# FFN RMSNorm factor by a ones-matmul with an in-place root, plus a start-up split of constant and input loads onto separate semaphores

A Trainium2 kernel in raw Bass, reviewed for correctness before it was run.

## The reference

~~~python
import math
import jax, jax.numpy as jnp
from jax import lax
import numpy as np
D_MODEL = 1024
BATCH = 1
SEQ = 512
DEPTH = 2
CHUNK = 64
N_HEADS_DN = 8
HEAD_DIM_DN = 128
KEY_WIDTH = N_HEADS_DN * HEAD_DIM_DN
SHORT_CONV = 4
CONV_CH = D_MODEL
DW_WIDTH = 31
D_FF = 2816
IN_COLS = 4 * KEY_WIDTH + 2 * N_HEADS_DN + 2 * CONV_CH + 2 * D_MODEL
EPS = 1e-6
kernel_name = 'hybrid_gdn_conformer_macaron_trunk'
def rmsnorm(x, w):
    xf = x.astype(jnp.float32)
    y = xf * lax.rsqrt(jnp.mean(xf * xf, axis=-1, keepdims=True) + EPS)
    return (y * w.astype(jnp.float32)).astype(x.dtype)
def l2norm(x):
    xf = x.astype(jnp.float32)
    return xf * lax.rsqrt(jnp.sum(xf * xf, axis=-1, keepdims=True) + EPS)
def swiglu(x, w_gate, w_up, w_down):
    return (jax.nn.silu(x @ w_gate) * (x @ w_up)) @ w_down
def causal_depthwise_conv(x, w):
    width = w.shape[0]
    return lax.conv_general_dilated(
        x, w[:, None, :].astype(x.dtype), window_strides=(1,),
        padding=[(width - 1, 0)], dimension_numbers=('NWC', 'WIO', 'NWC'),
        feature_group_count=x.shape[-1])
def gated_delta_chunked(q, k, v, g, beta):
    bsz, seq, heads, dk = q.shape
    dv = v.shape[-1]
    n_chunks = seq // CHUNK
    def to_chunks(t):
        return t.reshape(bsz, n_chunks, CHUNK, heads, -1).transpose(0, 3, 1, 2, 4)
    q, k, v = to_chunks(q), to_chunks(k), to_chunks(v)
    g = g.reshape(bsz, n_chunks, CHUNK, heads).transpose(0, 3, 1, 2)
    beta = beta.reshape(bsz, n_chunks, CHUNK, heads).transpose(0, 3, 1, 2)
    gc = jnp.cumsum(g, axis=-1)
    idx = jnp.arange(CHUNK)
    strict = idx[:, None] > idx[None, :]
    incl = idx[:, None] >= idx[None, :]
    diff = gc[..., :, None] - gc[..., None, :]
    decay_strict = jnp.exp(jnp.where(strict, diff, -jnp.inf))
    decay_incl = jnp.exp(jnp.where(incl, diff, -jnp.inf))
    kb = k * beta[..., None]
    m = jnp.einsum('bhnid,bhnjd->bhnij', kb, k) * decay_strict
    eye = jnp.eye(CHUNK, dtype=m.dtype)
    rhs = jnp.concatenate([v * beta[..., None], kb * jnp.exp(gc)[..., None]], axis=-1)
    sol = lax.linalg.triangular_solve(eye + m, rhs, left_side=True, lower=True)
    u, w = sol[..., :dv], sol[..., dv:]
    attn = jnp.einsum('bhnid,bhnjd->bhnij', q, k) * decay_incl
    g_last = gc[..., -1]
    qd = q * jnp.exp(gc)[..., None]
    kd = k * jnp.exp(g_last[..., None] - gc)[..., None]
    xs = tuple(jnp.moveaxis(t, 2, 0) for t in (u, w, qd, kd, attn, jnp.exp(g_last)))
    def step(state, inp):
        u_c, w_c, qd_c, kd_c, a_c, eg = inp
        v_new = u_c - jnp.einsum('bhck,bhkv->bhcv', w_c, state)
        o = jnp.einsum('bhck,bhkv->bhcv', qd_c, state) + jnp.einsum('bhij,bhjv->bhiv', a_c, v_new)
        state = state * eg[..., None, None] + jnp.einsum('bhck,bhcv->bhkv', kd_c, v_new)
        return state, o
    s0 = jnp.zeros((bsz, heads, dk, dv), jnp.float32)
    _, o = lax.scan(step, s0, xs)
    return o.transpose(1, 0, 3, 2, 4).reshape(bsz, seq, heads, dv)
def hybrid_mixer(h, w_in, qkv_conv_w, a_log, dt_bias, head_norm, w_a_out,
                 dw_conv_w, dw_conv_b, conv_norm, w_b_out, w_o):
    bsz, seq, _ = h.shape
    proj = h @ w_in
    bounds = np.cumsum([3 * KEY_WIDTH, KEY_WIDTH, N_HEADS_DN, N_HEADS_DN, 2 * CONV_CH]).tolist()
    qkv, g_out, a, b, glu, gates = jnp.split(proj, bounds, axis=-1)
    qkv = jax.nn.silu(causal_depthwise_conv(qkv, qkv_conv_w))
    q, k, v = jnp.split(qkv, 3, axis=-1)
    shp = (bsz, seq, N_HEADS_DN, HEAD_DIM_DN)
    q = l2norm(q.reshape(shp)) * (HEAD_DIM_DN ** -0.5)
    k = l2norm(k.reshape(shp))
    v = v.reshape(shp).astype(jnp.float32)
    beta = jax.nn.sigmoid(b.astype(jnp.float32))
    g = -jnp.exp(a_log.astype(jnp.float32)) * jax.nn.softplus(
        a.astype(jnp.float32) + dt_bias.astype(jnp.float32))
    o = gated_delta_chunked(q, k, v, g, beta)
    o = rmsnorm(o, head_norm) * jax.nn.silu(g_out.reshape(shp).astype(jnp.float32))
    y_a = o.reshape(bsz, seq, KEY_WIDTH).astype(h.dtype) @ w_a_out
    val, gt = jnp.split(glu, 2, axis=-1)
    c = val * jax.nn.sigmoid(gt)
    c = causal_depthwise_conv(c, dw_conv_w) + dw_conv_b
    c = jax.nn.silu(rmsnorm(c, conv_norm))
    y_b = c @ w_b_out
    gate_a, gate_b = jnp.split(gates, 2, axis=-1)
    merged = jax.nn.sigmoid(gate_a) * y_a + jax.nn.sigmoid(gate_b) * y_b
    return merged @ w_o
def setup_inputs(seed: int = 0) -> dict:
    key = jax.random.key(seed)
    ks = jax.random.split(key, 24)
    def nrm(k, shape, scale):
        return jax.random.normal(k, shape, jnp.float32) * scale
    def gain(k, shape):
        return 1.0 + 0.02 * jax.random.normal(k, shape, jnp.float32)
    dt = jnp.exp(jax.random.uniform(ks[9], (DEPTH, N_HEADS_DN), jnp.float32,
                                    minval=float(np.log(1e-3)), maxval=float(np.log(1e-1))))
    return {
        'x': nrm(ks[0], (BATCH, SEQ, D_MODEL), 1.0),
        'ffn1_norm': gain(ks[1], (DEPTH, D_MODEL)),
        'ffn1_w_gate': nrm(ks[2], (DEPTH, D_MODEL, D_FF), D_MODEL ** -0.5),
        'ffn1_w_up': nrm(ks[3], (DEPTH, D_MODEL, D_FF), D_MODEL ** -0.5),
        'ffn1_w_down': nrm(ks[4], (DEPTH, D_FF, D_MODEL), D_FF ** -0.5),
        'mix_norm': gain(ks[5], (DEPTH, D_MODEL)),
        'w_in': nrm(ks[6], (DEPTH, D_MODEL, IN_COLS), D_MODEL ** -0.5),
        'qkv_conv_w': nrm(ks[7], (DEPTH, SHORT_CONV, 3 * KEY_WIDTH), SHORT_CONV ** -0.5),
        'a_log': jnp.log(jax.random.uniform(ks[8], (DEPTH, N_HEADS_DN), jnp.float32,
                                            minval=1.0, maxval=16.0)),
        'dt_bias': dt + jnp.log(-jnp.expm1(-dt)),
        'head_norm': gain(ks[10], (DEPTH, HEAD_DIM_DN)),
        'w_a_out': nrm(ks[11], (DEPTH, KEY_WIDTH, D_MODEL), KEY_WIDTH ** -0.5),
        'dw_conv_w': nrm(ks[12], (DEPTH, DW_WIDTH, CONV_CH), DW_WIDTH ** -0.5),
        'dw_conv_b': nrm(ks[13], (DEPTH, CONV_CH), 0.02),
        'conv_norm': gain(ks[14], (DEPTH, CONV_CH)),
        'w_b_out': nrm(ks[15], (DEPTH, CONV_CH, D_MODEL), CONV_CH ** -0.5),
        'w_o': nrm(ks[16], (DEPTH, D_MODEL, D_MODEL), D_MODEL ** -0.5),
        'ffn2_norm': gain(ks[17], (DEPTH, D_MODEL)),
        'ffn2_w_gate': nrm(ks[18], (DEPTH, D_MODEL, D_FF), D_MODEL ** -0.5),
        'ffn2_w_up': nrm(ks[19], (DEPTH, D_MODEL, D_FF), D_MODEL ** -0.5),
        'ffn2_w_down': nrm(ks[20], (DEPTH, D_FF, D_MODEL), D_FF ** -0.5),
        'final_norm': gain(ks[21], (D_MODEL,)),
    }
def reference(x, ffn1_norm, ffn1_w_gate, ffn1_w_up, ffn1_w_down, mix_norm, w_in,
              qkv_conv_w, a_log, dt_bias, head_norm, w_a_out, dw_conv_w, dw_conv_b,
              conv_norm, w_b_out, w_o, ffn2_norm, ffn2_w_gate, ffn2_w_up, ffn2_w_down,
              final_norm):
    for l in range(DEPTH):
        x = x + 0.5 * swiglu(rmsnorm(x, ffn1_norm[l]), ffn1_w_gate[l], ffn1_w_up[l], ffn1_w_down[l])
        x = x + hybrid_mixer(rmsnorm(x, mix_norm[l]), w_in[l], qkv_conv_w[l], a_log[l], dt_bias[l],
                             head_norm[l], w_a_out[l], dw_conv_w[l], dw_conv_b[l], conv_norm[l],
                             w_b_out[l], w_o[l])
        x = x + 0.5 * swiglu(rmsnorm(x, ffn2_norm[l]), ffn2_w_gate[l], ffn2_w_up[l], ffn2_w_down[l])
    return rmsnorm(x, final_norm)
_drawn_inputs = setup_inputs
def setup_inputs(seed=0):
    import zlib
    import numpy as np
    out = dict(_drawn_inputs(seed))
    spreads = {}
    factors = {'ffn1_norm': 4.189,
     'mix_norm': 3.152,
     'head_norm': 24.451,
     'dw_conv_b': 11.435,
     'conv_norm': 36.358,
     'ffn2_norm': 15.62,
     'final_norm': 20.375}
    for name, (base, spread) in spreads.items():
        noise = np.random.default_rng([zlib.crc32(name.encode()), seed]).standard_normal(out[name].shape)
        drawn = base * np.exp(spread * noise) if base else spread * noise
        out[name] = __import__('jax').numpy.asarray(drawn.astype(out[name].dtype))
    for name, factor in factors.items():
        out[name] = (out[name] * factor).astype(out[name].dtype)
    return out
~~~

## The kernel before

This version passed the check below.

Parts that the change does not touch are left out, as marked.

~~~python
from contextlib import ExitStack
import numpy as np
import concourse.bass as bass
from concourse import mybir
from concourse.alu_op_type import AluOpType as ALU
P = 128
DEPTH, SEQ, D, FF, HEADS = 2, 512, 1024, 2816, 8
KT = D // P
FT = FF // P
NC = SEQ // P
TAPS, SC = 31, 4
EPS = 1e-6
SLOTS = 4
UNIT = KT * P
DSPLIT = [(0, 8), (8, 16), (16, 22)]
F32, F32R = mybir.dt.float32, mybir.dt.float32r
ACT = mybir.ActivationFunctionType
R_F1, R_D1, R_H, R_T, R_O, R_F2, R_D2, R_LAYER = 0, 11, 17, 29, 37, 39, 50, 56
V_F1, V_D1, V_T, V_O, V_F2, V_D2, V_LAYER = 0, 11, 17, 23, 25, 36, 42
G_LAYER = 14
PRE = 3
C_Q, C_K, C_V, C_G, C_AB, C_VAL, C_GT, C_GA, C_GB = 0, D, 2 * D, 3 * D, 4 * D, 4 * D + 16, 5 * D + 16, 6 * D + 16, 7 * D + 16
PR_DW, PR_B, PR_CN, PR_F1, PR_MIX, PR_F2, PR_QKV, PR_N = 0, 31, 32, 33, 34, 35, 36, 48
I_ID, I_INCL, I_STRICT, I_M1T, I_LV = 0, 1, 2, 3, 4
LEVELS = 6
AB_V, AB_G = 15, 13
HS_G, HS_GC, HS_NEG, HS_BETA, HS_KD, HS_GL, HS_N = 0, 1, 2, 3, 4, 5, 6
# ... lines 28 to 44 left out
PE_ORDER = "H H so H H gr H H kt sk fb kk H H kq H H vt H H H x2t H H y0 H H H H xy0 xt0".split()
# ... lines 46 to 50 left out
HALVES = 12
assert PE_ORDER.count("H") == 6 * HALVES, PE_ORDER.count("H")
PE_STEPS = [x for x in PE_ORDER if x not in ("H", "so", "fb")]
PE_TAIL = ["so", "fb"]
DVE_STEPS = ["hs", "gbc", "kT", "qT", "vT", "dmin", "skE", "rden", "bnk2", "NT", "m1", "x2T", "attnT"]
# ... lines 56 to 60 left out
DVE_TAIL = ["og", "vE", "fbc", "oF", "ohi", "olo"]
ACT_STEPS = ["thk", "thq", "thv", "ksq", "sgc", "decT", "eg", "kd", "X2", "vs", "qsq"]
POOL_STEPS = ["decs", "deci", "rk", "qd"]
ACT_DENSE = ["q_raw", "q_tap", "k_raw", "k_tap", "v_raw", "v_tap", "g_th", "val", "gt_th"]
DVE_DENSE = ["dcol", "q1", "q2", "q3", "k1", "k2", "k3", "v1", "v2", "v3", "sg", "craw"]
def trunk(nc, x, ffn1_norm, ffn1_w_gate, ffn1_w_up, ffn1_w_down, mix_norm, w_in, qkv_conv_w, a_log,
# ... lines 67 to 69 left out
    with ExitStack() as ctx:
# ... lines 71 to 92 left out
        fbc = sb("fbc", [NC, P])
        hf = [sb(f"hf{i}", [SEQ]) for i in range(2)]
        hnw = sb("hnw", [1])
        hnh = sb("hnh", [1])
        hb = [*hf, *sqb]
        arena = place[0]
        act_hi = sb("act_hi", [FT, SEQ], F32R)
        act_lo = sb("act_lo", [FT, SEQ], F32R)
        sg_f, a_f = hf, sqb
        ffn_end = place[0]
        place[0] = arena
        o_hi = sb("o_hi", [HEADS, SEQ], F32R)
        o_lo = sb("o_lo", [HEADS, SEQ], F32R)
# ... lines 106 to 119 left out
        S, R, VN = (sb(n, [P]) for n in ("S", "R", "VN"))
# ... lines 121 to 149 left out
        thA, thB, t0, t1 = hf[0], hf[1], sqb[0], sqb[1]
        csum, csq = hf[1], (hf[0], sqb[0])
        bank = [ctx.enter_context(nc.psum_tensor(f"bank{i}", [P, SEQ], F32)) for i in range(8)]
        def sem(name):
            return ctx.enter_context(nc.semaphore(name))
        const_in = sem("const_in")
        init = sem("init")
        raw_landed = [sem(f"raw_landed{s}") for s in range(SLOTS)]
        hi_done = sem("hi_done")
        lo_v = sem("lo_v")
        lo_g = sem("lo_g")
        used = sem("used")
        xt_done = sem("xt_done")
# ... lines 163 to 172 left out
        hlo_g = sem("hlo_g")
        hlo_v = sem("hlo_v")
        silu_done = sem("silu_done")
        gs_done = sem("gs_done")
        ub_done = sem("ub_done")
        hx_done = sem("hx_done")
        rinv_done = sem("rinv_done")
        prod_done = sem("prod_done")
        acthi_done = sem("acthi_done")
        actlo_done = sem("actlo_done")
        par_in = sem("par_in")
        par_t = sem("par_t")
        par_done = sem("par_done")
        wab_in = sem("wab_in")
        abhi_done = sem("abhi_done")
        ablo_done = sem("ablo_done")
        ab_pe = sem("ab_pe")
        ab_v = sem("ab_v")
        ab_a = sem("ab_a")
        taps = sem("taps")
# ... lines 193 to 224 left out
        X_TILES = 8 + 24 * DEPTH
        def chunked(t):
            return t[:, :].rearrange("p (c i) -> p c i", c=NC)
        def each_chunk(i):
            return cst[:, i:i + 1, :].broadcast_to([P, NC, P])
        def spread(cols):
            return cols.rearrange("p (c o) -> p c o", o=1).broadcast_to([P, NC, P])
        @block.sync
        def _(sp):
            sp.dma_start(cst[:, :, :], consts).then_inc(const_in, 16)
            for k in range(NC):
                sp.dma_start(raw[k][:, :], x[0, k * P:(k + 1) * P, :]).then_inc(const_in, 16)
            w_in_v = w_in.rearrange("l (k p) c -> l p k c", p=P)
            def unit(Rd, own, mine, c, src, kts=KT):
                if mine is not None:
                    sp.wait_ge(mine, own * 4 + (c + 1))
                dst = raw[c % SLOTS][:, 0:kts * P].rearrange("p (k c) -> p k c", k=kts)
                sp.dma_start(dst, src).then_inc(raw_landed[c % SLOTS], 16)
            def ffn_units(l, w_gate, w_up, w_down, r_f, v_f, r_d, v_d):
                wg, wu, wd = (w.rearrange("l (k p) c -> l p k c", p=P) for w in (w_gate, w_up, w_down))
# ... lines 245 to 248 left out
                with sp.Fori(0, 2) as i:
                    for c in range(12):
                        a, b = DSPLIT[c % 3]
                        src = wd[l, :, a:b, ds(i * 512 + (c // 3) * P, P)]
                        unit(l * R_LAYER + i * 3 + r_d, l * V_LAYER + i * 3 + v_d, lo_v, c, src, b - a)
            sp.wait_ge(init, 4)
            with sp.Fori(0, DEPTH) as l:
                sp.wait_ge(par_t, l + 1)
                sp.dma_start(prow[PR_DW:PR_DW + TAPS, :], dw_conv_w[l]).then_inc(par_in, 16)
                for row, v in ((PR_B, dw_conv_b), (PR_CN, conv_norm), (PR_F1, ffn1_norm), (PR_MIX, mix_norm), (PR_F2, ffn2_norm)):
                    sp.dma_start(prow[row:row + 1, :], v[ds(l, 1), :]).then_inc(par_in, 16)
                for t in range(SC):
                    sp.dma_start(prow[PR_QKV + 3 * t:PR_QKV + 3 * t + 3, :],
                                 qkv_conv_w[l, t].rearrange("(q c) -> q c", q=3)).then_inc(par_in, 16)
                sp.wait_ge(xt_done, NC)
                ffn_units(l, ffn1_w_gate, ffn1_w_up, ffn1_w_down, R_F1, V_F1, R_D1, V_D1)
                sp.wait_ge(lo_v, l * (V_LAYER * 4) + (V_T * 4 + SLOTS))
                head_cols = (C_Q, C_K, C_V, C_G, C_VAL, C_GT)
                def head_units(hd, Rd, G, c0, ts=range(6), every=False):
                    for t in ts:
                        unit(Rd, G, lo_g if every or c0 + t >= SLOTS else None, c0 + t, w_in_v[l, :, :, ds(hd * P + head_cols[t], P)])
                head_units(0, l * R_LAYER + R_H, l * G_LAYER, 0, range(SLOTS))
                sp.wait_ge(x_upd, l * 24 + 16)
                sp.dma_start(wab_raw[:, :, :], w_in_v[l, :, :, C_AB:C_AB + 16]).then_inc(wab_in, 16)
                sp.dma_start(alb[:, 0, :], a_log[ds(l, 1), :].broadcast_to([P, HEADS])).then_inc(wab_in, 16)
                sp.dma_start(alb[:, 1, :], dt_bias[ds(l, 1), :].broadcast_to([P, HEADS])).then_inc(wab_in, 16)
                sp.dma_start(hnw[:, :], head_norm[l].rearrange("(p o) -> p o", o=1)).then_inc(wab_in, 16)
                head_units(0, l * R_LAYER + R_H, l * G_LAYER, 0, range(SLOTS, 6))
                head_units(1, l * R_LAYER + R_H, l * G_LAYER, 6)
# ... lines 278 to 295 left out
                ffn_units(l, ffn2_w_gate, ffn2_w_up, ffn2_w_down, R_F2, V_F2, R_D2, V_D2)
            sp.wait_ge(par_t, DEPTH + 1)
            sp.dma_start(prow[:, :], final_norm.rearrange("(o c) -> o c", o=1).broadcast_to([P, D])).then_inc(par_in, 16)
            for c in range(NC):
                for half in range(2):
                    sp.wait_ge(fin_y, 2 * c + half + 1)
                    sp.dma_start(out[0, c * P:(c + 1) * P, half * 512:half * 512 + 512],
                                 raw[c][:, half * 512:half * 512 + 512]).then_inc(stored, 16)
            sp.wait_ge(stored, 16 * 2 * NC)
        @block.tensor
        def _(pe):
            def mm(o, a, b, start=True, stop=True, **kw):
                return nc.tensor.matmul(o, a, b, start=start, stop=stop, **kw)
            def three(bk, slot, kk, a_hi, a_lo, k, first, last, only=None):
                w = slice(kk * P, kk * P + P)
                r = None
# ... lines 312 to 314 left out
                return r
            def norm_stats(rn):
                pe.wait_ge(ssq_done, rn * 6 + 6)
                pe.wait_ge(sq_done, rn * 8 + 8)
                for c in range(NC):
                    mm(bank[6][:, c:c + 1], ssq[:, c * P:c * P + P], ones[:, 0:1], stop=False)
                    m = mm(bank[6][:, c:c + 1], sqb[(KT - 1) % 2][:, c * P:c * P + P], ones[:, 0:1], start=False)
                m.then_inc(stat, 1)
            def norm_spread(nf):
                pe.wait_ge(fbc_done, nf + 1)
                for c in range(NC):
                    m = mm(bank[7][:, c * P:c * P + P], fbc[:, c, :], ident)
                m.then_inc(bc, 1)
            def ffn(l, w, r_f, v_f, r_d, v_d, nrm_i, nf, base_upd):
                def unit(i, c, first=False):
                    pe.wait_ge(lo_v, l * (V_LAYER * 4) + i * 4 + (v_f * 4 + c + 1 + SLOTS))
                    pe.wait_ge((gs_done, ub_done)[c % 2], l * (2 * FT) + i * 2 + (w * FT + c // 2 + 1))
                    for k in range(KT):
                        if first:
                            pe.wait_ge(hx_done, l * 16 + (w * 8 + k + 1))
                        m = three(c, c, k, h_hi, h_lo, k, k == 0, k == KT - 1)
                    m.then_inc(used, 1)
                for c in range(4):
                    unit(0, c, c == 0)
                    if c == 0:
                        norm_stats(l * 3 + nrm_i)
                    if c == 1:
                        norm_spread(nf)
                with pe.Fori(0, FT // 2 - 1) as i:
                    for c in range(4):
                        unit(i + 1, c)
                with pe.Fori(0, 2) as i:
                    for j in range(4):
                        pe.wait_ge(x_upd, l * 24 + i * 4 + (base_upd + j - 1))
                        for q in range(3):
                            c = 3 * j + q
                            pe.wait_ge(lo_v, l * (V_LAYER * 4) + i * 12 + (v_d * 4 + c + 1 + SLOTS))
                            a, b = DSPLIT[q]
                            for k in range(a, b):
                                if j == 0:
                                    pe.wait_ge(actlo_done, l * (2 * FT) + (w * FT + k + 1))
                                m = three(4 + j % 2, c % SLOTS, k - a, act_hi, act_lo, k, k == 0, k == FT - 1)
                            m.then_inc(used, 1)
            pe.wait_ge(const_in, 16 * (1 + NC))
            pe.wait_ge(init, 4)
            for c in range(NC):
                for k in range(KT):
                    m = nc.tensor.transpose(bank[k][:, c * P:c * P + P], raw[c][:, k * P:k * P + P], ident)
                m.then_inc(xt_done, 1)
            with pe.Fori(0, DEPTH) as l:
                pe.wait_ge(par_in, l * 160 + 160)
                pe.wait_ge(x_upd, l * 24 + 2)
                for k in range(KT):
                    m = nc.tensor.transpose(bank[k // 4][:, k % 4 * P:k % 4 * P + P], prow[:, k * P:k * P + P], ident)
                m.then_inc(par_t, 1)
                ffn(l, 0, R_F1, V_F1, R_D1, V_D1, 0, l * 4, 8)
                norm_stats(l * 3 + 1)
                norm_spread(l * 4 + 1)
                pe.wait_ge(ablo_done, l + 1)
                for k in range(KT):
                    pe.wait_ge((hlo_g, hlo_v)[k % 2], l * 4 + (k // 2 + 1))
                    for j, (wt, at) in enumerate(((wab_hi, h_hi), (wab_hi, h_lo), (wab_lo, h_hi))):
                        m = mm(bank[0][0:16, :], wt[:, k, :], at[:, k, :], start=(k == 0 and j == 0), stop=(k == KT - 1 and j == 2))
                m.then_inc(ab_pe, 1)
                def ab_turn():
                    pe.wait_ge(ab_v, l * AB_V + 1)
                    for c in range(NC):
                        m = mm(bank[1][:, c * 16:c * 16 + 16], abT[0:16, c * P:c * P + P], cst[0:16, I_ID, 0:16])
                    m.then_inc(ab_pe, 1)
                def ab_sums():
                    pe.wait_ge(ab_v, l * AB_V + AB_G)
                    mm(bank[1][:, 0:32], incl, hsc[:, :, HS_G, :])
                    mm(bank[1][:, 32:64], ones[:, :], hsc[:, :, HS_G, :]).then_inc(ab_pe, 1)
                def dense_half(s, Rg, c0, rd):
                    t, part = divmod(s, HALVES)
                    slot = (c0 + t) % SLOTS
                    if part == 0:
                        pe.wait_ge(lo_g, Rg * 4 + (c0 + t + 1 + SLOTS))
                        if t < 2:
                            last = l * 8 + 7 if rd is None else rd - 1
                            pe.wait_ge(ac_ds.sem, ac_ds.after(last, ("val", "gt_th")[t]))
                        elif rd is None:
                            pe.wait_ge(gate_done, l * (2 * PRE) + (t - 1))
# ... lines 398 to 534 left out
                for c in range(NC):
                    mm(bank[5][:, 8 + c:9 + c], csum[:, c * P:c * P + P], ones[:, 0:1], stop=False)
                    m = mm(bank[5][:, 8 + c:9 + c], csq[(KT - 1) % 2][:, c * P:c * P + P], ones[:, 0:1], start=False)
                m.then_inc(stat, 1)
                def first_unit(c):
                    if c < 2 * SLOTS:
# ... lines 541 to 543 left out
                for m_ in range(PRE):
                    c = 2 * PRE + m_
                    first_unit(c)
                    for k in range(KT):
                        if m_ == 0 and k == 2:
                            pe.wait_ge(var_done, l * 4 + 3)
                            tail("so", last)
                        if m_ == 0 and k == 4:
                            pe.wait_ge(gate_done, l * (2 * PRE) + 5)
                            pe.wait_ge(fbc_done, l * 4 + 3)
                            for q in range(NC):
                                m = mm(bank[6][:, q * P:q * P + P], fbc[:, q, :], ident)
                            m.then_inc(bc, 1)
                        if m_ == 0 and k == KT - 1:
                            tail("fb", last)
                            pe.wait_ge(ve_tl.sem, ve_tl.after(last, "olo"))
                        m = three(m_, c % SLOTS, k, o_hi, o_lo, k, k == 0, k == KT - 1)
                    m.then_inc(used, 1)
# ... lines 562 to 569 left out
                N = KT - PRE
# ... lines 571 to 582 left out
                with pe.Fori(0, 2) as i:
                    for j in range(4):
                        pe.wait_ge(lo_v, l * (V_LAYER * 4) + i * 4 + (V_O * 4 + j + 1 + SLOTS))
                        pe.wait_ge(x_upd, l * 24 + i * 4 + (16 + j - 1))
                        for k in range(KT):
                            if j == 0:
# ... lines 589 to 602 left out
        def _(act):
            def hi(Rd, c):
                act.wait_ge(raw_landed[c % SLOTS], Rd * 16 + 16 * (c // SLOTS + 1))
                act.wait_ge(used, Rd * 4 + (c + 1))
                nc.scalar.activation(w_hi[c % SLOTS][:, :], raw[c % SLOTS][:, :], ACT.Copy).then_inc(hi_done, 1)
            def square_x(rn, m, upd):
                act.wait_ge(x_upd, upd)
                if m >= 3:
                    act.wait_ge(ssq_done, rn * 6 + (m - 2))
                dst = ssq if m == 0 else sqb[m % 2]
                nc.scalar.activation(dst[:, :], xT[:, m, :], ACT.Square).then_inc(sq_done, 1)
            def norm_hi(nh, l):
                for k in range(KT):
                    act.wait_ge(hf_done, l * 8 + (k + 1))
                    nc.scalar.activation(h_hi[:, k, :], hb[k % 4][:, :], ACT.Copy).then_inc(hhi_done, 1)
            def x_hi(k, row):
                nc.scalar.activation(h_hi[:, k, :], xT[:, k, :], ACT.Copy, scale=pcol[:, k, row:row + 1]).then_inc(hhi_done, 1)
            def ffn(l, w, r_f, r_d, nrm_i, upd0):
                with act.Fori(0, FT // 2) as i:
                    Rd = l * R_LAYER + i + r_f
# ... lines 623 to 632 left out
                        if c % 3 == 2:
                            m = 4 * i + c // 3
                            square_x(l * 3 + nrm_i + 1, m, l * 24 + (upd0 + m + 1))
                        if last and w == 0:
                            hi(l * R_LAYER + (r_d + 3 * i), c + 4)
            for m in range(KT):
                square_x(0, m, m + 1)
            with act.Fori(0, DEPTH) as l:
                hi(l * R_LAYER, 0)
                act.wait_ge(par_done, l + 1)
                for k in range(KT):
                    x_hi(k, PR_F1)
                for c in range(1, 4):
                    hi(l * R_LAYER, c)
                ffn(l, 0, R_F1, R_D1, 0, 8)
                act.wait_ge(wab_in, l * 64 + 64)
# ... lines 649 to 660 left out
                def dense_steps(t, Rd, c0, rd):
# ... lines 662 to 669 left out
                    elif t < 3:
                        n, dst, acc = (("q", q_raw, qa), ("k", k_raw, ka), ("v", v_raw, va))[t]
                        act.wait_ge(ve_ds.sem, ve_ds.after(rd - 1, f"{n}3"))
                        nc.scalar.activation(dst[:, SC - 1:], bk[:, :], ACT.Copy).then_inc(*ac_ds.step(f"{n}_raw"))
                        act.wait_ge(ve_dn.sem, ve_dn.after(rd - 1, f"{n}T"))
                        if n == "v":
# ... lines 676 to 773 left out
                N = KT - PRE
# ... lines 775 to 795 left out
        def _(dve):
            tt, ts, stt = nc.vector.tensor_tensor, nc.vector.tensor_scalar, nc.vector.scalar_tensor_tensor
            def lo(Rd, Vd, c):
                dve.wait_ge(hi_done, Rd * 4 + (c + 1))
                tt(w_lo[c % SLOTS][:, :], raw[c % SLOTS][:, :], w_hi[c % SLOTS][:, :].bitcast(F32), ALU.subtract).then_inc(lo_v, 1)
            def norm_factor(rn, nf):
                dve.wait_ge(stat, nf + 1)
                ts(nrm[:, 0, :], bank[6][:, 0:NC], 1.0 / D, EPS, ALU.mult, ALU.add).then_inc(var_done, 1)
            def norm_fbc(nf):
                dve.wait_ge(rs_done, nf + 1)
                nc.vector.tensor_copy(fbc[:, :, :], spread(nrm[:, 1, :])).then_inc(fbc_done, 1)
            def norm_h(nh, nf, row, l):
                norm_factor(nh, nf)
                norm_fbc(nf)
                dve.wait_ge(bc, nf + 1)
                for k in range(KT + 1):
                    if k < KT:
                        if k >= 4:
                            dve.wait_ge((hlo_g, hlo_v)[k % 2], l * 4 + ((k - 4) // 2 + 1))
                        stt(out=hb[k % 4][:, :], in0=xT[:, k, :], scalar=pcol[:, k, row:row + 1], in1=bank[7][:, :],
                            op0=ALU.mult, op1=ALU.mult).then_inc(hf_done, 1)
# ... lines 817 to 819 left out
            def add_x(m, Rd, c, upd, scale, bk):
                dve.wait_ge(used, Rd * 4 + (c + 1 + SLOTS))
                stt(out=xT[:, m, :], in0=bank[bk][:, :], scalar=scale, in1=xT[:, m, :], op0=ALU.mult, op1=ALU.add).then_inc(x_upd, 1)
            def x_rest(k, row, nh):
                dve.wait_ge(hhi_done, nh * 8 + (k + 1))
                stt(out=h_lo[:, k, :], in0=xT[:, k, :], scalar=pcol[:, k, row:row + 1], in1=h_hi[:, k, :].bitcast(F32),
                    op0=ALU.mult, op1=ALU.subtract).then_inc(hx_done, 1)
            def ffn(l, w, r_f, v_f, r_d, v_d, nrm_i, nf, row):
                norm_factor(None, nf)
                norm_fbc(nf)
                dve.wait_ge(bc, nf + 1)
                nc.vector.tensor_copy(ssq[:, :], bank[7][:, :]).then_inc(rinv_done, 1)
                with dve.Fori(0, FT // 2) as i:
                    Rd, Vd = l * R_LAYER + i + r_f, l * V_LAYER + i + v_f
                    for c in range(4):
                        f = c // 2
                        n = l * (2 * FT) + i * 2 + (w * FT + f)
                        dve.wait_ge(used, Rd * 4 + (c + 1 + SLOTS))
                        if c % 2 == 0:
                            dve.wait_ge(rinv_done, l * 2 + (w + 1))
                            tt(sg_f[f][:, :], bank[c][:, :], ssq[:, :], ALU.mult).then_inc(gs_done, 1)
                        else:
                            tt(a_f[f][:, :], bank[c][:, :], ssq[:, :], ALU.mult).then_inc(ub_done, 1)
                            dve.wait_ge(ub_done, n + (1 + 2))
                            dve.wait_ge(silu_done, n + 1)
                            tt(a_f[f][:, :], sg_f[f][:, :], a_f[f][:, :], ALU.mult).then_inc(prod_done, 1)
                            dve.wait_ge(prod_done, n + 1)
                            ts(act_hi[:, i * 2 + f, :], a_f[f][:, :], 1.0, None, ALU.mult).then_inc(acthi_done, 1)
                            dve.wait_ge(acthi_done, n + 1)
                            tt(act_lo[:, i * 2 + f, :], a_f[f][:, :], act_hi[:, i * 2 + f, :].bitcast(F32), ALU.subtract).then_inc(actlo_done, 1)
                        lo(Rd, Vd, c + 4)
                for i in range(2):
                    for c in range(12):
                        if not (i == 1 and c >= 8):
                            lo(l * R_LAYER + (r_d + 3 * i), None, c + 4)
                        if c % 3 == 2:
                            add_x(4 * i + c // 3, l * R_LAYER + (r_d + 3 * i), c, None, 0.5, 4 + (c // 3) % 2)
            nc.vector.memset(ones[:, :], 1.0).then_inc(init, 1)
            nc.vector.memset(pw[:, 0, :], -0.5).then_inc(init, 1)
            nc.vector.memset(pw[:, 1, :], 0.5).then_inc(init, 1)
            nc.vector.memset(prow[:, :], 0.0).then_inc(init, 1)
            dve.wait_ge(xt_done, NC)
            for k in range(KT):
                nc.vector.tensor_copy(xT[:, k, :], bank[k][:, :]).then_inc(x_upd, 1)
            with dve.Fori(0, DEPTH) as l:
                lo(l * R_LAYER, None, 0)
                dve.wait_ge(par_t, l + 2)
                for a, b, f in ((PR_DW, PR_B, 0.5), (PR_B, PR_CN, 1.0), (PR_CN, PR_F1, 0.5), (PR_F1, PR_QKV, 1.0), (PR_QKV, PR_N, 0.5)):
                    for half in range(2):
                        pv = bank[half][:, :].rearrange("p (k r) -> p k r", k=4)
                        last = ts(pcol[:, 4 * half:4 * half + 4, a:b], pv[:, :, a:b], f, None, ALU.mult)
                last.then_inc(par_done, 1)
                for k in range(KT):
                    x_rest(k, PR_F1, l * 3)
                for c in range(1, 4):
                    lo(l * R_LAYER, None, c)
                ffn(l, 0, R_F1, V_F1, R_D1, V_D1, 0, l * 4, PR_F1)
                dve.wait_ge(abhi_done, l + 1)
                tt(wab_lo[:, :, :], wab_raw[:, :, :], wab_hi[:, :, :].bitcast(F32), ALU.subtract).then_inc(ablo_done, 1)
                for r in (q_raw, k_raw, v_raw):
                    nc.vector.memset(r[:, 0:SC - 1], 0.0)
                nc.vector.memset(c_raw[:, 0:TAPS - 1], 0.0).then_inc(init, 1)
                norm_h(l * 3 + 1, l * 4 + 1, PR_MIX, l)
                n = [0]
# ... lines 884 to 896 left out
                ab_step(ts(sv, e, 2.0, None, ALU.add))
                nc.vector.reciprocal(sv, sv).then_inc(ab_v, 1)
                n[0] += 1
                dve.wait_ge(ab_v, l * AB_V + n[0])
                ab_step(tt(sv, sv, e, ALU.mult))
                ab_step(tt(s2, sv, sv, ALU.mult))
                ts(po, s2, 1.0 / 17, 1.0 / 15, ALU.mult, ALU.add).then_inc(ab_h, 1)
                hcount = 1
                for q in (13, 11, 9, 7, 5, 3, 1):
                    dve.wait_ge(ab_h, l * 17 + hcount)
                    tt(po, po, s2, ALU.mult).then_inc(ab_h, 1)
                    dve.wait_ge(ab_h, l * 17 + hcount + 1)
                    ts(po, po, 1.0 / q, None, ALU.add).then_inc(ab_h, 1)
                    hcount += 2
                dve.wait_ge(ab_h, l * 17 + hcount)
# ... lines 912 to 929 left out
                def head(dense, hn, rn, before=True):
# ... lines 931 to 1066 left out
                    if dn:
                        for c in range(NC):
# ... lines 1069 to 1073 left out
                            pe_(f"vn{c}")
                            ts(VN[:, :], bank[1][:, 0:P], sm[:, 2, c:c + 1], None, ALU.mult).then_inc(*ve_dn.step(f"vn{c}"))
                            fill()
                            if c < NC - 1:
                                pe_(f"os{c}")
                                if c == 0:
                                    ts(S[:, :], bank[2][:, 0:P], 1.0, None, ALU.mult).then_inc(*ve_dn.step("s0"))
                                else:
                                    me(f"s{c - 1}")
                                    stt(out=S[:, :], in0=S[:, :], scalar=hs[:, HS_GL, c:c + 1], in1=bank[2][:, 0:P],
                                        op0=ALU.mult, op1=ALU.add).then_inc(*ve_dn.step(f"s{c}"))
                                fill()
                        fill(TAPS)
# ... lines 1087 to 1105 left out
                    a.then_inc(*ve_tl.step(name))
                dve.wait_ge(wab_in, l * 64 + 64)
                ts(hnh[:, :], hnw[:, :], 0.5, None, ALU.mult).then_inc(hn_done, 1)
                dve.wait_ge(hn_done, l + 1)
                head((l * 8, 0), None, None)
                ab_sums()
                head((l * 8 + 1, 1), 0, l * 8, before=False)
                with dve.Fori(0, 3) as p:
                    for half in range(2):
                        head((l * 8 + p * 2 + (2 + half), p * 2 + (2 + half)), p * 2 + (1 + half), l * 8 + p * 2 + (1 + half))
                head(None, 7, l * 8 + 7)
                last, Rt = l * 8 + 7, l * R_LAYER + R_T
                def c_norm(k):
# ... lines 1119 to 1122 left out
                def c_silu(k):
                    dve.wait_ge(cth_done, l * 8 + (k + 1))
                    stt(out=hb[k % 4][:, :], in0=cth[k % 2][:, :], scalar=1.0, in1=hb[k % 4][:, :], op0=ALU.add, op1=ALU.mult).then_inc(cp_done, 1)
                def c_rest(k):
                    dve.wait_ge(chi_done, l * 8 + (k + 1))
                    tt(c_lo[:, k, :], hb[k % 4][:, :], c_hi[:, k, :].bitcast(F32), ALU.subtract).then_inc(clo_v, 1)
                def gated(n):
                    dve.wait_ge(used, Rt * 4 + (2 * PRE + n + 1 + SLOTS))
                    dve.wait_ge(gate_done, (l + 1) * (2 * PRE))
                    stt(out=mg[:, n, :], in0=mg[:, n, :], scalar=1.0, in1=bank[n][:, :], op0=ALU.add, op1=ALU.mult).then_inc(t_done, 1)
                dve.wait_ge(stat, l * 4 + 3)
                ts(nrm[:, 0, :], bank[5][:, 8:8 + NC], 1.0 / D, EPS, ALU.mult, ALU.add).then_inc(var_done, 1)
                tail("og", last)
                norm_fbc(l * 4 + 2)
                lo(Rt, None, 8)
                tail("vE", last)
                lo(Rt, None, 9)
                tail("fbc", last)
                tail("oF", last)
                tail("ohi", last, 7)
                tail("olo", last, 7)
                dve.wait_ge(bc, l * 4 + 3)
                c_norm(0)
                c_norm(1)
                for k in range(KT):
                    if k + 2 < KT:
                        c_norm(k + 2)
                    c_silu(k)
# ... lines 1151 to 1157 left out
                for n in range(1, 2 * PRE):
# ... lines 1159 to 1161 left out
                    if n >= PRE:
                        dve.wait_ge(t_done, l * (2 * PRE) + (n + 1))
                        tt(mg[:, n - PRE, :], mg[:, n - PRE, :], mg[:, n, :], ALU.add).then_inc(mg_done, 1)
                N = KT - PRE
                with dve.Fori(0, N) as m:
                    Rd = l * R_LAYER + m + (R_T + 3)
                    n = l * (2 * N) + m * 2
                    for c in range(4):
                        if c >= 2:
# ... lines 1171 to 1173 left out
                            stt(out=(t0, t1)[c - 2][:, :], in0=(thA, thB)[c - 2][:, :], scalar=1.0, in1=bank[c][:, :],
                                op0=ALU.add, op1=ALU.mult).then_inc(ta_done, 1)
                        if c == 3:
                            dve.wait_ge(ta_done, n + 4)
                            tt(mg[:, m + PRE, :], t0[:, :], t1[:, :], ALU.add).then_inc(mg_done, 1)
                        lo(Rd, None, c + 4)
                for k in range(1, KT, 2):
# ... lines 1181 to 1188 left out
            norm_factor(None, 4 * DEPTH)
            dve.wait_ge(rs_done, 4 * DEPTH + 1)
            dve.wait_ge(par_in, DEPTH * 160 + 16)
            for c in range(NC):
# ... lines 1193 to 1199 left out
        def _(pool):
# ... lines 1201 to 1204 left out
            for st in (pe_dn, ve_dn, ac_dn, po_dn, pe_tl, ve_tl, ac_tl, po_tl, ac_ds, ve_ds):
                pool.sem_inc(st.sem, len(st.names))
            def lo(Rd, c):
                pool.wait_ge(hi_done, Rd * 4 + (c + 1))
                tt(w_lo[c % SLOTS][:, :], raw[c % SLOTS][:, :], w_hi[c % SLOTS][:, :].bitcast(F32), ALU.subtract).then_inc(lo_g, 1)
            def sum_squares(done, sums, n, base):
                for m in range(1, n + 1):
                    pool.wait_ge(done, base * 8 + (m + 1))
                    if m > 1:
                        pool.wait_ge(sums, base * n + (m - 1))
                    tt(ssq[:, :], ssq[:, :], sqb[m % 2][:, :], ALU.add).then_inc(sums, 1)
            def inverse_root(nf):
                pool.wait_ge(var_done, nf + 1)
                tt(nrm[:, 1, :], nrm[:, 0, :], pw[:, 0, :], ALU.pow).then_inc(rs_done, 1)
            def h_rest(nh, l):
                for k in range(0, KT, 2):
                    pool.wait_ge(hhi_done, nh * 8 + (k + 1))
                    tt(h_lo[:, k, :], hb[k % 4][:, :], h_hi[:, k, :].bitcast(F32), ALU.subtract).then_inc(hlo_g, 1)
            pool.wait_ge(init, 4)
            sum_squares(sq_done, ssq_done, KT - 2, 0)
            with pool.Fori(0, DEPTH) as l:
                inverse_root(l * 4)
                sum_squares(sq_done, ssq_done, KT - 2, l * 3 + 1)
                Rh = l * R_LAYER + R_H
                inverse_root(l * 4 + 1)
                h_rest(l * 3 + 1, l)
                for c in range(SLOTS):
                    lo(Rh, c)
                def c_sum(m):
                    pool.wait_ge(cf_done, l * 8 + (m + 1))
                    if m > 1:
                        pool.wait_ge(csq_done, l * 6 + (m - 1))
                    tt(csum[:, :], csum[:, :], csq[m % 2][:, :], ALU.add).then_inc(csq_done, 1)
                def head(Rd, c0, rn, before=True, gates=False):
                    def ac(n):
                        pool.wait_ge(ac_dn.sem, ac_dn.after(rn, n))
                    def ve(n):
                        pool.wait_ge(ve_dn.sem, ve_dn.after(rn, n))
                    if rn is not None:
                        if before:
                            mean_root(rn - 1)
                        ac("decT")
                        pool.wait_ge(pe_tl.sem, pe_tl.after(rn - 1, "fb"))
                        tt(chunked(decs), chunked(dec), each_chunk(I_STRICT), ALU.mult).then_inc(*po_dn.step("decs"))
                        tt(chunked(attn), chunked(dec), each_chunk(I_INCL), ALU.mult).then_inc(*po_dn.step("deci"))
                        ve("skE")
                        tt(sm[:, 3, :], sm[:, 0, :], pw[:, 1, :], ALU.pow).then_inc(*po_dn.step("rk"))
                        lo(Rd, c0 + 3)
                        ac("eg")
# ... lines 1254 to 1260 left out
                def mean_root(rn):
                    pool.wait_ge(ve_tl.sem, ve_tl.after(rn, "vE"))
                    tt(sm[:, 5, :], sm[:, 4, :], pw[:, 0, :], ALU.pow).then_inc(*po_tl.step("rs"))
                head(Rh, 0, None)
                lo(Rh, 8)
# ... lines 1266 to 1275 left out
                for k in range(0, KT, 2):
                    pool.wait_ge(chi_done, l * 8 + (k + 1))
                    tt(c_lo[:, k, :], hb[k % 4][:, :], c_hi[:, k, :].bitcast(F32), ALU.subtract).then_inc(clo_g, 1)
                for k in range(0, KT, 2):
                    pool.wait_ge(mghi_done, l * 8 + (k + 1))
                    tt(mg_lo[:, k, :], mg[:, k, :], mg_hi[:, k, :].bitcast(F32), ALU.subtract).then_inc(mglo_g, 1)
                sum_squares(sq_done, ssq_done, KT - 2, l * 3 + 2)
                inverse_root(l * 4 + 3)
                sum_squares(sq_done, ssq_done, KT - 2, l * 3 + 3)
            inverse_root(4 * DEPTH)
_INS = ["x", "ffn1_norm", "ffn1_w_gate", "ffn1_w_up", "ffn1_w_down", "mix_norm", "w_in", "qkv_conv_w", "a_log",
        "dt_bias", "head_norm", "w_a_out", "dw_conv_w", "dw_conv_b", "conv_norm", "w_b_out", "w_o", "ffn2_norm",
        "ffn2_w_gate", "ffn2_w_up", "ffn2_w_down", "final_norm"]
def kernel(**inputs):
# ... lines 1290 to 1293 left out
    for name in _INS + ["consts"]:
        a = constants() if name == "consts" else np.ascontiguousarray(inputs[name])
        arrays[f"in_{name}"] = a
        args.append(nc.dram_tensor(f"in_{name}", a.shape, mybir.dt.from_np(a.dtype), kind="ExternalInput").ap())
    out = nc.dram_tensor("out_x", (1, SEQ, D), F32, kind="ExternalOutput").ap()
# ... lines 1299 to 1301 left out
~~~

## The change

The change shortens two critical paths. At start-up the identity and each block of x get their own semaphores, so PE transposes begin as data lands. The first squares go to separate buffers in the idle FFN arena, and the FFN gain columns are published early through `par_norm`. In both FFNs the token sums come from an all-ones matmul that is already broadcast over partitions, so the factor needs no second spread through PE. DVE scales the sums into `ssq`, Pool raises them to -0.5 in place, and the FFN loop multiplies by `ssq` as before.

~~~diff
--- before.py
+++ after.py
@@ -95,8 +95,10 @@
         hnw = sb("hnw", [1])
         hnh = sb("hnh", [1])
         hb = [*hf, *sqb]
         arena = place[0]
+        x_sq = sb("x_sq", [KT, SEQ])
+        place[0] = arena
         act_hi = sb("act_hi", [FT, SEQ], F32R)
         act_lo = sb("act_lo", [FT, SEQ], F32R)
         sg_f, a_f = hf, sqb
         ffn_end = place[0]
@@ -152,8 +154,10 @@
         bank = [ctx.enter_context(nc.psum_tensor(f"bank{i}", [P, SEQ], F32)) for i in range(8)]
         def sem(name):
             return ctx.enter_context(nc.semaphore(name))
         const_in = sem("const_in")
+        ident_in = sem("ident_in")
+        x_in = [sem(f"x_in{k}") for k in range(NC)]
         init = sem("init")
         raw_landed = [sem(f"raw_landed{s}") for s in range(SLOTS)]
         hi_done = sem("hi_done")
         lo_v = sem("lo_v")
@@ -175,15 +179,15 @@
         silu_done = sem("silu_done")
         gs_done = sem("gs_done")
         ub_done = sem("ub_done")
         hx_done = sem("hx_done")
-        rinv_done = sem("rinv_done")
         prod_done = sem("prod_done")
         acthi_done = sem("acthi_done")
         actlo_done = sem("actlo_done")
         par_in = sem("par_in")
         par_t = sem("par_t")
         par_done = sem("par_done")
+        par_norm = sem("par_norm")
         wab_in = sem("wab_in")
         abhi_done = sem("abhi_done")
         ablo_done = sem("ablo_done")
         ab_pe = sem("ab_pe")
@@ -230,11 +234,11 @@
         def spread(cols):
             return cols.rearrange("p (c o) -> p c o", o=1).broadcast_to([P, NC, P])
         @block.sync
         def _(sp):
-            sp.dma_start(cst[:, :, :], consts).then_inc(const_in, 16)
+            sp.dma_start(cst[:, 0:1, :], consts[:, 0:1, :]).then_inc(ident_in, 16)
             for k in range(NC):
-                sp.dma_start(raw[k][:, :], x[0, k * P:(k + 1) * P, :]).then_inc(const_in, 16)
+                sp.dma_start(raw[k][:, :], x[0, k * P:(k + 1) * P, :]).then_inc(x_in[k], 16)
             w_in_v = w_in.rearrange("l (k p) c -> l p k c", p=P)
             def unit(Rd, own, mine, c, src, kts=KT):
                 if mine is not None:
                     sp.wait_ge(mine, own * 4 + (c + 1))
@@ -251,8 +255,9 @@
                         a, b = DSPLIT[c % 3]
                         src = wd[l, :, a:b, ds(i * 512 + (c // 3) * P, P)]
                         unit(l * R_LAYER + i * 3 + r_d, l * V_LAYER + i * 3 + v_d, lo_v, c, src, b - a)
             sp.wait_ge(init, 4)
+            sp.dma_start(cst[:, 1:, :], consts[:, 1:, :]).then_inc(const_in, 16)
             with sp.Fori(0, DEPTH) as l:
                 sp.wait_ge(par_t, l + 1)
                 sp.dma_start(prow[PR_DW:PR_DW + TAPS, :], dw_conv_w[l]).then_inc(par_in, 16)
                 for row, v in ((PR_B, dw_conv_b), (PR_CN, conv_norm), (PR_F1, ffn1_norm), (PR_MIX, mix_norm), (PR_F2, ffn2_norm)):
@@ -319,8 +324,13 @@
                 for c in range(NC):
                     mm(bank[6][:, c:c + 1], ssq[:, c * P:c * P + P], ones[:, 0:1], stop=False)
                     m = mm(bank[6][:, c:c + 1], sqb[(KT - 1) % 2][:, c * P:c * P + P], ones[:, 0:1], start=False)
                 m.then_inc(stat, 1)
+            def token_sums(rn):
+                pe.wait_ge(ssq_done, rn * 6 + 6)
+                pe.wait_ge(sq_done, rn * 8 + 8)
+                mm(bank[7][:, :], ones[:, :], ssq[:, :], stop=False)
+                mm(bank[7][:, :], ones[:, :], sqb[(KT - 1) % 2][:, :], start=False).then_inc(stat, 1)
             def norm_spread(nf):
                 pe.wait_ge(fbc_done, nf + 1)
                 for c in range(NC):
                     m = mm(bank[7][:, c * P:c * P + P], fbc[:, c, :], ident)
@@ -336,11 +346,9 @@
                     m.then_inc(used, 1)
                 for c in range(4):
                     unit(0, c, c == 0)
                     if c == 0:
-                        norm_stats(l * 3 + nrm_i)
-                    if c == 1:
-                        norm_spread(nf)
+                        token_sums(l * 3 + nrm_i)
                 with pe.Fori(0, FT // 2 - 1) as i:
                     for c in range(4):
                         unit(i + 1, c)
                 with pe.Fori(0, 2) as i:
@@ -354,11 +362,12 @@
                                 if j == 0:
                                     pe.wait_ge(actlo_done, l * (2 * FT) + (w * FT + k + 1))
                                 m = three(4 + j % 2, c % SLOTS, k - a, act_hi, act_lo, k, k == 0, k == FT - 1)
                             m.then_inc(used, 1)
-            pe.wait_ge(const_in, 16 * (1 + NC))
+            pe.wait_ge(ident_in, 16)
             pe.wait_ge(init, 4)
             for c in range(NC):
+                pe.wait_ge(x_in[c], 16)
                 for k in range(KT):
                     m = nc.tensor.transpose(bank[k][:, c * P:c * P + P], raw[c][:, k * P:k * P + P], ident)
                 m.then_inc(xt_done, 1)
             with pe.Fori(0, DEPTH) as l:
@@ -368,9 +377,9 @@
                     m = nc.tensor.transpose(bank[k // 4][:, k % 4 * P:k % 4 * P + P], prow[:, k * P:k * P + P], ident)
                 m.then_inc(par_t, 1)
                 ffn(l, 0, R_F1, V_F1, R_D1, V_D1, 0, l * 4, 8)
                 norm_stats(l * 3 + 1)
-                norm_spread(l * 4 + 1)
+                norm_spread(l * 2)
                 pe.wait_ge(ablo_done, l + 1)
                 for k in range(KT):
                     pe.wait_ge((hlo_g, hlo_v)[k % 2], l * 4 + (k // 2 + 1))
                     for j, (wt, at) in enumerate(((wab_hi, h_hi), (wab_hi, h_lo), (wab_lo, h_hi))):
@@ -381,8 +390,9 @@
                     for c in range(NC):
                         m = mm(bank[1][:, c * 16:c * 16 + 16], abT[0:16, c * P:c * P + P], cst[0:16, I_ID, 0:16])
                     m.then_inc(ab_pe, 1)
                 def ab_sums():
+                    pe.wait_ge(const_in, 16)
                     pe.wait_ge(ab_v, l * AB_V + AB_G)
                     mm(bank[1][:, 0:32], incl, hsc[:, :, HS_G, :])
                     mm(bank[1][:, 32:64], ones[:, :], hsc[:, :, HS_G, :]).then_inc(ab_pe, 1)
                 def dense_half(s, Rg, c0, rd):
@@ -549,9 +559,9 @@
                             pe.wait_ge(var_done, l * 4 + 3)
                             tail("so", last)
                         if m_ == 0 and k == 4:
                             pe.wait_ge(gate_done, l * (2 * PRE) + 5)
-                            pe.wait_ge(fbc_done, l * 4 + 3)
+                            pe.wait_ge(fbc_done, l * 2 + 2)
                             for q in range(NC):
                                 m = mm(bank[6][:, q * P:q * P + P], fbc[:, q, :], ident)
                             m.then_inc(bc, 1)
                         if m_ == 0 and k == KT - 1:
@@ -635,12 +645,14 @@
                             square_x(l * 3 + nrm_i + 1, m, l * 24 + (upd0 + m + 1))
                         if last and w == 0:
                             hi(l * R_LAYER + (r_d + 3 * i), c + 4)
             for m in range(KT):
-                square_x(0, m, m + 1)
+                act.wait_ge(x_upd, m + 1)
+                dst = ssq if m == 0 else sqb[1] if m == KT - 1 else x_sq[:, m, :]
+                nc.scalar.activation(dst[:, :], xT[:, m, :], ACT.Square).then_inc(sq_done, 1)
             with act.Fori(0, DEPTH) as l:
                 hi(l * R_LAYER, 0)
-                act.wait_ge(par_done, l + 1)
+                act.wait_ge(par_norm, l + 1)
                 for k in range(KT):
                     x_hi(k, PR_F1)
                 for c in range(1, 4):
                     hi(l * R_LAYER, c)
@@ -806,9 +818,9 @@
                 nc.vector.tensor_copy(fbc[:, :, :], spread(nrm[:, 1, :])).then_inc(fbc_done, 1)
             def norm_h(nh, nf, row, l):
                 norm_factor(nh, nf)
                 norm_fbc(nf)
-                dve.wait_ge(bc, nf + 1)
+                dve.wait_ge(bc, l * 2 + 1)
                 for k in range(KT + 1):
                     if k < KT:
                         if k >= 4:
                             dve.wait_ge((hlo_g, hlo_v)[k % 2], l * 4 + ((k - 4) // 2 + 1))
@@ -824,20 +836,18 @@
                 dve.wait_ge(hhi_done, nh * 8 + (k + 1))
                 stt(out=h_lo[:, k, :], in0=xT[:, k, :], scalar=pcol[:, k, row:row + 1], in1=h_hi[:, k, :].bitcast(F32),
                     op0=ALU.mult, op1=ALU.subtract).then_inc(hx_done, 1)
             def ffn(l, w, r_f, v_f, r_d, v_d, nrm_i, nf, row):
-                norm_factor(None, nf)
-                norm_fbc(nf)
-                dve.wait_ge(bc, nf + 1)
-                nc.vector.tensor_copy(ssq[:, :], bank[7][:, :]).then_inc(rinv_done, 1)
+                dve.wait_ge(stat, nf + 1)
+                ts(ssq[:, :], bank[7][:, :], 1.0 / D, EPS, ALU.mult, ALU.add).then_inc(var_done, 1)
                 with dve.Fori(0, FT // 2) as i:
                     Rd, Vd = l * R_LAYER + i + r_f, l * V_LAYER + i + v_f
                     for c in range(4):
                         f = c // 2
                         n = l * (2 * FT) + i * 2 + (w * FT + f)
                         dve.wait_ge(used, Rd * 4 + (c + 1 + SLOTS))
                         if c % 2 == 0:
-                            dve.wait_ge(rinv_done, l * 2 + (w + 1))
+                            dve.wait_ge(rs_done, nf + 1)
                             tt(sg_f[f][:, :], bank[c][:, :], ssq[:, :], ALU.mult).then_inc(gs_done, 1)
                         else:
                             tt(a_f[f][:, :], bank[c][:, :], ssq[:, :], ALU.mult).then_inc(ub_done, 1)
                             dve.wait_ge(ub_done, n + (1 + 2))
@@ -861,15 +871,18 @@
             dve.wait_ge(xt_done, NC)
             for k in range(KT):
                 nc.vector.tensor_copy(xT[:, k, :], bank[k][:, :]).then_inc(x_upd, 1)
             with dve.Fori(0, DEPTH) as l:
-                lo(l * R_LAYER, None, 0)
                 dve.wait_ge(par_t, l + 2)
-                for a, b, f in ((PR_DW, PR_B, 0.5), (PR_B, PR_CN, 1.0), (PR_CN, PR_F1, 0.5), (PR_F1, PR_QKV, 1.0), (PR_QKV, PR_N, 0.5)):
+                for a, b, f in ((PR_F1, PR_QKV, 1.0), (PR_DW, PR_B, 0.5), (PR_B, PR_CN, 1.0), (PR_CN, PR_F1, 0.5), (PR_QKV, PR_N, 0.5)):
+                    if a == PR_DW:
+                        last.then_inc(par_norm, 1)
                     for half in range(2):
                         pv = bank[half][:, :].rearrange("p (k r) -> p k r", k=4)
                         last = ts(pcol[:, 4 * half:4 * half + 4, a:b], pv[:, :, a:b], f, None, ALU.mult)
                 last.then_inc(par_done, 1)
+                lo(l * R_LAYER, None, 0)
+                dve.wait_ge(par_done, l + 1)
                 for k in range(KT):
                     x_rest(k, PR_F1, l * 3)
                 for c in range(1, 4):
                     lo(l * R_LAYER, None, c)
@@ -1108,8 +1121,9 @@
                 ts(hnh[:, :], hnw[:, :], 0.5, None, ALU.mult).then_inc(hn_done, 1)
                 dve.wait_ge(hn_done, l + 1)
                 head((l * 8, 0), None, None)
                 ab_sums()
+                dve.wait_ge(const_in, 16)
                 head((l * 8 + 1, 1), 0, l * 8, before=False)
                 with dve.Fori(0, 3) as p:
                     for half in range(2):
                         head((l * 8 + p * 2 + (2 + half), p * 2 + (2 + half)), p * 2 + (1 + half), l * 8 + p * 2 + (1 + half))
@@ -1140,9 +1154,9 @@
                 tail("fbc", last)
                 tail("oF", last)
                 tail("ohi", last, 7)
                 tail("olo", last, 7)
-                dve.wait_ge(bc, l * 4 + 3)
+                dve.wait_ge(bc, l * 2 + 2)
                 c_norm(0)
                 c_norm(1)
                 for k in range(KT):
                     if k + 2 < KT:
@@ -1215,16 +1229,23 @@
                     tt(ssq[:, :], ssq[:, :], sqb[m % 2][:, :], ALU.add).then_inc(sums, 1)
             def inverse_root(nf):
                 pool.wait_ge(var_done, nf + 1)
                 tt(nrm[:, 1, :], nrm[:, 0, :], pw[:, 0, :], ALU.pow).then_inc(rs_done, 1)
+            def ffn_root(nf):
+                pool.wait_ge(var_done, nf + 1)
+                tt(ssq[:, :], ssq[:, :], pw[:, 0, 0:1].broadcast_to([P, SEQ]), ALU.pow).then_inc(rs_done, 1)
             def h_rest(nh, l):
                 for k in range(0, KT, 2):
                     pool.wait_ge(hhi_done, nh * 8 + (k + 1))
                     tt(h_lo[:, k, :], hb[k % 4][:, :], h_hi[:, k, :].bitcast(F32), ALU.subtract).then_inc(hlo_g, 1)
             pool.wait_ge(init, 4)
-            sum_squares(sq_done, ssq_done, KT - 2, 0)
+            for m in range(1, KT - 1):
+                pool.wait_ge(sq_done, m + 1)
+                if m > 1:
+                    pool.wait_ge(ssq_done, m - 1)
+                tt(ssq[:, :], ssq[:, :], x_sq[:, m, :], ALU.add).then_inc(ssq_done, 1)
             with pool.Fori(0, DEPTH) as l:
-                inverse_root(l * 4)
+                ffn_root(l * 4)
                 sum_squares(sq_done, ssq_done, KT - 2, l * 3 + 1)
                 Rh = l * R_LAYER + R_H
                 inverse_root(l * 4 + 1)
                 h_rest(l * 3 + 1, l)
@@ -1279,9 +1300,9 @@
                 for k in range(0, KT, 2):
                     pool.wait_ge(mghi_done, l * 8 + (k + 1))
                     tt(mg_lo[:, k, :], mg[:, k, :], mg_hi[:, k, :].bitcast(F32), ALU.subtract).then_inc(mglo_g, 1)
                 sum_squares(sq_done, ssq_done, KT - 2, l * 3 + 2)
-                inverse_root(l * 4 + 3)
+                ffn_root(l * 4 + 3)
                 sum_squares(sq_done, ssq_done, KT - 2, l * 3 + 3)
             inverse_root(4 * DEPTH)
 _INS = ["x", "ffn1_norm", "ffn1_w_gate", "ffn1_w_up", "ffn1_w_down", "mix_norm", "w_in", "qkv_conv_w", "a_log",
         "dt_bias", "head_norm", "w_a_out", "dw_conv_w", "dw_conv_b", "conv_norm", "w_b_out", "w_o", "ffn2_norm",
~~~

## The check

The check is the build for the chip, then a run in the instruction-level simulator with its race detector on. The run must end, and the outputs must be finite and agree with the reference within bounds. The ways it can end:

A. it passes
B. a data race: two accesses to the same memory (SBUF, PSUM or DRAM) that nothing orders, a PSUM bank conflict among them
C. a semaphore race: a wait that different increments can meet, or an increment or clear that is not ordered with a wait and can change what the wait sees
D. deadlock or hang: instructions wait on each other for ever, whether the build finds the cycle, the simulator stops, or the run times out
E. NaN or inf turns up in an output or on the way
F. wrong values: finite, but they differ from the reference by more than the check allows
G. a read of memory that was never written or still holds another tile's data, or an access out of bounds
H. the build refuses the kernel: no space, an operand or instruction that the hardware rules do not allow, or a check of the builder such as low-precision accumulation
I. the chip stops the program with an error

## The review, before the run

**Norm counters.** Per layer, `stat`, `var_done` and `rs_done` still rise four times: ffn1, mix, conv, ffn2.
- The FFN keeps its share through `token_sums`, the DVE `ts(ssq...)` and `ffn_root`. Waits such as `stat, nf + 1`, `var_done, l * 4 + 3` and the final `rs_done, 4 * DEPTH + 1` = 9 still fit.
- `fbc_done` and `bc` fall to two per layer. Mix waits `l * 2 + 1` on both sides and conv waits `l * 2 + 2`. Every visible user was renumbered.

**`ssq`.** ACT writes m=0 and Pool adds six squares. PE reads after `ssq_done` rn*6+6 and `sq_done` rn*8+8.
- DVE overwrites `ssq` only after `stat`. Pool overwrites it after `var_done`. DVE reads it after `rs_done, nf + 1`.
- The c=1 read has no wait of its own, but it follows c=0's wait on the same engine.
- The next writer is ACT's square m=0, behind an `x_upd` that DVE raises after its last `ssq` read.

**`bank[7]`.** `token_sums` now writes this bank earlier than the old spread did.
- It waits for eight squares, and each square waits for its `x_upd`. That covers the initial DVE copy of bank 7 in layer 0 and all DVE mixer work before ffn2.
- DVE reads the bank after `stat`. After ffn1 the next PE write is mix's `norm_spread`, behind `fbc_done`, which DVE raises later.
- The two matmuls are start/accumulate over the whole bank at N=512, which fits one bank. `ones.T @ ssq` gives the token sum on every partition, so the layout matches `bank[c]`.

**`x_sq` over `act_hi`.** It takes 16 KB at the arena base, inside `act_hi`'s 44 KB.
- ACT writes m=1..6 and Pool reads them. The sixth `ssq_done` leads through PE's `stat` to DVE, which writes `act_hi` only later.
- m=7 goes to `sqb[1]`, the buffer `token_sums` reads. `a_f` reuses it only after `stat`.
- Other arena residents are already clobbered by every FFN.

**Constants.** `cst[:, 0:1, :]` is I_ID and is covered by `ident_in`. The other planes are written to disjoint bytes.
- PE waits `const_in` before `incl`. DVE waits before the first delta head.
- Pool reads the masks only after ACT's `decT`, which needs DVE's `dmin`, issued after DVE's wait. The ordering is therefore transitive.
- The old threshold 16*(1+NC) is gone from PE. A remaining wait on it in omitted code would hang, but none is visible.

**x loads.** There is one semaphore per DMA and `raw[c]` is read after `x_in[c]`. Weights reuse the slots after `xt_done, NC`.

**Parameters.** `par_norm` is attached to the second half's `ts` of the PR_F1..PR_QKV group, so all eight k are written when ACT runs `x_hi`.
- Later ACT reads of other columns sit behind DVE semaphores raised after the whole group.
- DVE's own `x_rest` gained `par_done, l + 1`.
- ACT reads `pcol[:, k, 33]` while DVE still writes `pcol[:, 0:4, 0:31]`. These are interleaved but byte-disjoint. Only a detector that compares bounding ranges would object.

**Deadlock.** Moving `lo(l * R_LAYER, None, 0)` behind the `par_t` wait is safe.
- In layer 1, PE's transposes need `par_in`, which SP issues before that layer's weight units.
- SP's first four units need at most `lo_v` 172. That is the initial 4 plus the 168 of layer 0, so it does not need the moved `lo`.
- ACT's `hi(…, 0)` needs neither.

**Build.** The net gain is five semaphores, if `rinv_done` has no omitted use. `pw[:, 0, 0:1].broadcast_to` has the same form as `spread`. Slicing `consts` in three dimensions assumes it has `cst`'s shape, which the old whole-tensor DMA suggests.

**Numerics.** The formula is the same, in fp32 throughout.

**Least trusted.** The early `par_norm` release beside the running `pcol` writes, then omitted users of the non-identity planes of `cst`.

Chances: A 85, B 6, C 1, D 3, E 1, F 1, G 1, H 2, I 0.

Forecast: A.

## The result

The version passed the check.

## Which parts matter

Each of these was run through the same check:

- the change without its part at lines 1144 to 1283 (from `dve.wait_ge(bc, l * 4 + 3)`) of the kernel before: read memory that it had not written, or went out of bounds ("RuntimeError: Attempt to read data for sbuf tensor sqb1_70 (id: 27) accessed memory that's uninitialized")

## Why

The one run with a part left out bears on the new start-up squares. Without lines 1144 to 1283, Pool keeps `sum_squares(sq_done, ssq_done, KT - 2, 0)`, whose m=1 step reads `sqb[m % 2]`, that is `sqb[1]`, once `sq_done` is 2. ACT now sends m=1 to `x_sq[:, m, :]` and writes `sqb[1]` only for m=7, at the eighth increment. At Pool's m=1 read nothing visible has written `sqb[1]`, which fits the message naming `sqb1_70` as uninitialized. The producer's new addresses and the consumer's new loop must go in together.

In the full version, Pool waits `sq_done, m + 1` and adds `x_sq[:, m, :]` for m = 1 to 6, exactly the planes ACT wrote. Planes 0 and 7 of `x_sq` are never read. PE's `token_sums` takes the eighth square from `sqb[(KT - 1) % 2]`, which is `sqb[1]`, after `sq_done, rn * 8 + 8`. No earlier square uses `sqb[1]` now, so ACT needs no `ssq_done` wait before writing it.

`x_sq` takes 8 × 512 × 4 = 16 KiB at the arena base, under `act_hi` (44 KiB). Pool's sixth add raises `ssq_done` to 6. PE then raises `stat`, and DVE waits `stat, nf + 1` before the FFN loop that writes `act_hi`. Writing `act_hi` ahead of that wait could overwrite squares not yet summed (not run).

`ssq` passes from Pool to PE, DVE, Pool and DVE again. PE reads it after `ssq_done`. DVE overwrites it after `stat`, Pool takes the root after `var_done, nf + 1`, and DVE multiplies after `rs_done, nf + 1`. Without that last wait DVE could multiply by the mean square itself (not run).

The counters agree:
- `stat`, `var_done` and `rs_done` still rise four times a layer, so `nf` of `l * 4` and `l * 4 + 3` remain right for the FFNs.
- `fbc_done` and `bc` fall to two, and the waits became `l * 2 + 1` and `l * 2 + 2`.
- The omitted part also held `dve.wait_ge(bc, l * 2 + 2)`. The old `l * 4 + 3` asks for 3 in layer 0, where PE gives 2 before that point. DVE would wait there while PE's third increment lies in layer 1, which suggests a hang. The run stopped earlier, so this is not shown.
- Also in that part, the old `inverse_root(l * 4)` would leave `ssq` without its root. The run does not test that either.

`bank[7]` is safe in layer 0. DVE's copy of it is the eighth `x_upd`, which ACT's eighth square awaits, and PE awaits that square. The next write is the mix `norm_spread`, behind a `fbc_done` that DVE raises after reading the bank.

The split loads are ordered by `ident_in`, by `x_in[c]` before each block's transposes, and by `const_in` before PE uses `incl`. ACT's early `x_hi` follows `par_norm`, attached to the second half of the PR_F1 group. DVE's later writes go to other columns, and the detector raised nothing.

The evidence does not settle whether `par_norm`, the `par_done, l + 1` wait or the `const_in` waits are each needed. No run leaves them out one at a time, and some readers of the masks lie in lines not printed.

## On a chip

The pass does not show that start-up gets shorter on a chip, nor how accurate Pool's `ALU.pow` over `[P, SEQ]` is there; nothing shown covers either. It also gives no timing for that root, on which every first FFN multiply now waits through `rs_done, nf + 1`; that wait rests on the code.

## The review in hindsight

The forecast was right. The deciding step was following each square to its reader: "ACT writes m=1..6 and Pool reads them" and "m=7 goes to `sqb[1]`, the buffer `token_sums` reads." The run without lines 1144 to 1283 stopped at a read of unwritten `sqb1_70`, which fits this pairing. The counter check, "`fbc_done` and `bc` fall to two per layer", was also sound.

One flaw stands out. The review said Pool reads the masks only after ACT's `decT`, "which needs DVE's `dmin`", and called the ordering transitive. The wait of `decT` on `dmin` is in lines left out, so this was inferred from step names and should have been marked so.

The place named as least trusted, `par_norm` beside running `pcol` writes, drew no complaint in the passing run.

## What to carry to other kernels

When a change gives a producer new buffers, list for every index which buffer it writes and which the consumer reads at that semaphore count. In the run with a part left out, a consumer was left on the old buffer, and the run stopped at a read of memory nothing had written. When a counter rises fewer times per trip, recompute every wait on it, in every engine. Where a new buffer overlays an old one, follow the semaphores from its last read to the old buffer's first write.
